# Expert phase: stores of the activation blocks and the spread gate blocks to DRAM issued from the Scalar engine's queue

A Trainium2 kernel in raw Bass, reviewed for correctness before it was run.

## The reference

~~~python
import math
import jax, jax.numpy as jnp
from jax import lax
import numpy as np
D_MODEL = 1024
BATCH = 1
SEQ = 512
DEPTH = 1
DEC_BATCH = 8
DEC_SEQ = 8
PAST_LEN = 4096
PAGE_SIZE = 128
D_MIX = D_MODEL
DN_HEADS = 4
DN_DK = 128
DN_DV = 128
DN_QK = DN_HEADS * DN_DK
DN_V = DN_HEADS * DN_DV
DN_CONV = 4
DN_CHUNK = 64
QKV_DIM = 2 * DN_QK + DN_V
SG_GROUPS = 4
SG_CH = (D_MIX - DN_V) // SG_GROUPS
SG_WIDTH = SG_GROUPS * SG_CH
SG_CHUNK = 128
P_IN = QKV_DIM + DN_V + 2 * DN_HEADS + 2 * SG_WIDTH
MEM_LEN = 256
MEM_HEADS = 4
MEM_HD = D_MODEL // MEM_HEADS
PEER_HEADS = 8
PEER_NKEYS = 128
PEER_NEXP = PEER_NKEYS * PEER_NKEYS
PEER_DKEY = 128
PEER_TOPK = 16
PEER_BLOCK = 128
EPS = 1e-6
kernel_name = 'hymba_deltanet_sgu_peer_step'
F32 = jnp.float32
def _rmsnorm(x, g):
    xf = x.astype(F32)
    y = xf * lax.rsqrt(jnp.mean(xf * xf, axis=-1, keepdims=True) + EPS)
    return (y * g.astype(F32)).astype(x.dtype)
def _layernorm(x, g, b):
    xf = x.astype(F32)
    mu = jnp.mean(xf, axis=-1, keepdims=True)
    var = jnp.mean(jnp.square(xf - mu), axis=-1, keepdims=True)
    y = (xf - mu) * lax.rsqrt(var + EPS)
    return (y * g.astype(F32) + b.astype(F32)).astype(x.dtype)
def _l2norm(x):
    xf = x.astype(F32)
    return xf * lax.rsqrt(jnp.sum(xf * xf, axis=-1, keepdims=True) + EPS)
def _short_conv(x, buf, w):
    T = x.shape[1]
    xx = jnp.concatenate([buf.astype(x.dtype), x], axis=1)
    y = sum(xx[:, j:j + T, :] * w[j] for j in range(DN_CONV))
    return jax.nn.silu(y), xx[:, T:, :]
def _gated_delta(q, k, v, beta, g, S0):
    B, T = q.shape[0], q.shape[1]
    C = min(DN_CHUNK, T)
    n = -(-T // C)
    pad = n * C - T
    def prep(a):
        a = jnp.moveaxis(a.astype(F32), 1, 2)
        a = jnp.pad(a, [(0, 0), (0, 0), (0, pad)] + [(0, 0)] * (a.ndim - 3))
        return a.reshape(a.shape[:2] + (n, C) + a.shape[3:])
    q, k, v, beta, g = prep(q), prep(k), prep(v), prep(beta), prep(g)
    gc = jnp.cumsum(g, axis=-1)
    idx = jnp.arange(C)
    strict = idx[:, None] > idx[None, :]
    causal = idx[:, None] >= idx[None, :]
    diff = gc[..., :, None] - gc[..., None, :]
    kb = k * beta[..., None]
    A = jnp.einsum('bhncd,bhnsd->bhncs', kb, k) * jnp.exp(jnp.where(strict, diff, -jnp.inf))
    u = lax.linalg.triangular_solve(A, v * beta[..., None], left_side=True, lower=True, unit_diagonal=True)
    w = lax.linalg.triangular_solve(A, kb * jnp.exp(gc)[..., None], left_side=True, lower=True, unit_diagonal=True)
    qk = jnp.einsum('bhncd,bhnsd->bhncs', q, k) * jnp.exp(jnp.where(causal, diff, -jnp.inf))
    def step(S, xs):
        qn, kn, un, wn, gn, qkn = xs
        v_new = un - jnp.einsum('bhcd,bhde->bhce', wn, S)
        o = jnp.einsum('bhcd,bhde->bhce', qn * jnp.exp(gn)[..., None], S) + jnp.einsum('bhcs,bhse->bhce', qkn, v_new)
        glast = gn[..., -1]
        S = S * jnp.exp(glast)[..., None, None] + jnp.einsum(
            'bhcd,bhce->bhde', kn * jnp.exp(glast[..., None] - gn)[..., None], v_new)
        return S, o
    xs = tuple(jnp.moveaxis(a, 2, 0) for a in (q, k, u, w, gc, qk))
    S, o = lax.scan(step, S0.astype(F32), xs)
    o = jnp.moveaxis(o, 0, 2).reshape(B, DN_HEADS, n * C, DN_DV)[:, :, :T]
    return jnp.moveaxis(o, 1, 2), S
def _chunk_spatial_mix(v, w, b):
    B, T = v.shape[0], v.shape[1]
    nc = -(-T // SG_CHUNK)
    pad = nc * SG_CHUNK - T
    vp = jnp.pad(v, ((0, 0), (0, pad), (0, 0), (0, 0))).reshape(B, nc, SG_CHUNK, SG_GROUPS, SG_CH)
    tril = jnp.tril(jnp.ones((SG_CHUNK, SG_CHUNK), dtype=bool))
    wm = jnp.where(tril[None], w, jnp.zeros((), w.dtype))
    out = jnp.einsum('gts,bnsgc->bntgc', wm, vp) + b.T[None, None, :, :, None]
    return out.reshape(B, nc * SG_CHUNK, SG_GROUPS, SG_CH)[:, :T]
def _hybrid_mixer(n, S0, c0, w_in, conv_w, a_log, dt_bias, o_norm_g, sg_ln_g, sg_ln_b, sg_w, sg_b, w_out):
    B, T, _ = n.shape
    proj = n @ w_in
    o1 = QKV_DIM
    o2 = o1 + DN_V
    o3 = o2 + DN_HEADS
    o4 = o3 + DN_HEADS
    o5 = o4 + SG_WIDTH
    qkv, z, b_a, a_a, gu, gv = jnp.split(proj, [o1, o2, o3, o4, o5], axis=-1)
    qkv, conv_new = _short_conv(qkv, c0, conv_w)
    q, k, v = jnp.split(qkv, [DN_QK, 2 * DN_QK], axis=-1)
    q = _l2norm(q.reshape(B, T, DN_HEADS, DN_DK)) * (DN_DK ** -0.5)
    k = _l2norm(k.reshape(B, T, DN_HEADS, DN_DK))
    v = v.reshape(B, T, DN_HEADS, DN_DV)
    beta = jax.nn.sigmoid(b_a.astype(F32))
    g = -jnp.exp(a_log.astype(F32)) * jax.nn.softplus(a_a.astype(F32) + dt_bias.astype(F32))
    o, S = _gated_delta(q, k, v, beta, g, S0)
    o = _rmsnorm(o, o_norm_g) * jax.nn.silu(z.reshape(B, T, DN_HEADS, DN_DV).astype(F32))
    o_a = o.reshape(B, T, DN_V).astype(n.dtype)
    u = jax.nn.gelu(gu).reshape(B, T, SG_GROUPS, SG_CH)
    vv = _layernorm(jax.nn.gelu(gv).reshape(B, T, SG_GROUPS, SG_CH), sg_ln_g, sg_ln_b)
    o_b = (u * _chunk_spatial_mix(vv, sg_w, sg_b)).reshape(B, T, SG_WIDTH)
    y = jnp.concatenate([o_a, o_b.astype(n.dtype)], axis=-1) @ w_out
    return y, S, conv_new, vv.reshape(B, T, SG_WIDTH)
def _mem_kv(mem, g, wk, wv):
    m = _rmsnorm(mem, g)
    B, M = mem.shape[0], mem.shape[1]
    return (m @ wk).reshape(B, M, MEM_HEADS, MEM_HD), (m @ wv).reshape(B, M, MEM_HEADS, MEM_HD)
def _mem_attend(n, mk, mv, wq, wo):
    B, T, _ = n.shape
    q = (n @ wq).reshape(B, T, MEM_HEADS, MEM_HD)
    s = jnp.einsum('bthd,bmhd->bhtm', q, mk.astype(q.dtype)).astype(F32) * (MEM_HD ** -0.5)
    p = jax.nn.softmax(s, axis=-1).astype(n.dtype)
    o = jnp.einsum('bhtm,bmhd->bthd', p, mv.astype(n.dtype)).reshape(B, T, D_MODEL)
    return o @ wo
def _peer(n, wq, keys, u_tab, v_tab):
    B, T, D = n.shape
    N = B * T
    x = n.reshape(N, D)
    q = (x @ wq).reshape(N, PEER_HEADS, 2, PEER_DKEY // 2)
    s = jnp.einsum('thpd,hpkd->thpk', q, keys).astype(F32)
    sv, si = lax.top_k(s, PEER_TOPK)
    cand = sv[:, :, 0, :, None] + sv[:, :, 1, None, :]
    cv, ci = lax.top_k(cand.reshape(N, PEER_HEADS, PEER_TOPK * PEER_TOPK), PEER_TOPK)
    i1 = jnp.take_along_axis(si[:, :, 0], ci // PEER_TOPK, axis=-1)
    i2 = jnp.take_along_axis(si[:, :, 1], ci % PEER_TOPK, axis=-1)
    eidx = (i1 * PEER_NKEYS + i2).reshape(N, PEER_HEADS * PEER_TOPK)
    gate = jax.nn.softmax(cv, axis=-1).reshape(N, PEER_HEADS * PEER_TOPK)
    nb = -(-N // PEER_BLOCK)
    pad = nb * PEER_BLOCK - N
    xp = jnp.pad(x, ((0, pad), (0, 0))).reshape(nb, PEER_BLOCK, D)
    ip = jnp.pad(eidx, ((0, pad), (0, 0))).reshape(nb, PEER_BLOCK, -1)
    gp = jnp.pad(gate, ((0, pad), (0, 0))).reshape(nb, PEER_BLOCK, -1)
    def blk(args):
        xb, ib, gb = args
        h = jax.nn.gelu(jnp.einsum('tkd,td->tk', u_tab[ib], xb).astype(F32))
        return jnp.einsum('tk,tkd->td', (gb * h).astype(xb.dtype), v_tab[ib])
    out = lax.map(blk, (xp, ip, gp))
    return out.reshape(nb * PEER_BLOCK, D)[:N].reshape(B, T, D)
def _layer(h, mk, mv, S0, c0, w_in, conv_w, a_log, dt_bias, o_norm_g, sg_ln_g, sg_ln_b, sg_w, sg_b, w_out,
           norm_mix_g, norm_mem_g, w_mq, w_mo, norm_ffn_g, peer_wq, peer_keys, peer_u, peer_v):
    y, S, c, vrows = _hybrid_mixer(_rmsnorm(h, norm_mix_g), S0, c0, w_in, conv_w, a_log, dt_bias, o_norm_g,
                                   sg_ln_g, sg_ln_b, sg_w, sg_b, w_out)
    h = h + y
    h = h + _mem_attend(_rmsnorm(h, norm_mem_g), mk, mv, w_mq, w_mo)
    h = h + _peer(_rmsnorm(h, norm_ffn_g), peer_wq, peer_keys, peer_u, peer_v)
    return h, S, c, vrows
def setup_inputs(seed: int = 0) -> dict:
    key = jax.random.key(seed)
    ks = jax.random.split(key, 30)
    nrm = lambda k, shp, s: jax.random.normal(k, shp, F32) * s
    gain = lambda k, shp: 1.0 + 0.02 * jax.random.normal(k, shp, F32)
    dt = jnp.exp(jax.random.uniform(ks[10], (DEPTH, DN_HEADS), F32, math.log(1e-3), math.log(1e-1)))
    return {
        'x_prompt': nrm(ks[0], (BATCH, SEQ, D_MODEL), 1.0),
        'x_sample': nrm(ks[1], (DEC_BATCH, DEC_SEQ, D_MODEL), 1.0),
        'state_delta': nrm(ks[2], (DEPTH, DEC_BATCH, DN_HEADS, DN_DK, DN_DV), 0.1),
        'state_conv': nrm(ks[3], (DEPTH, DEC_BATCH, DN_CONV - 1, QKV_DIM), 1.0),
        'cache_mem_k': nrm(ks[4], (DEPTH, DEC_BATCH, MEM_LEN, MEM_HEADS, MEM_HD), 1.0),
        'cache_mem_v': nrm(ks[5], (DEPTH, DEC_BATCH, MEM_LEN, MEM_HEADS, MEM_HD), 1.0),
        'mem_prompt': nrm(ks[6], (BATCH, MEM_LEN, D_MODEL), 1.0),
        'w_in': nrm(ks[7], (DEPTH, D_MODEL, P_IN), D_MODEL ** -0.5),
        'conv_w': nrm(ks[8], (DEPTH, DN_CONV, QKV_DIM), DN_CONV ** -0.5),
        'a_log': jnp.log(jax.random.uniform(ks[9], (DEPTH, DN_HEADS), F32, 1.0, 16.0)),
        'dt_bias': dt + jnp.log(-jnp.expm1(-dt)),
        'o_norm_g': gain(ks[11], (DEPTH, DN_DV)),
        'sg_ln_g': gain(ks[12], (DEPTH, SG_GROUPS, SG_CH)),
        'sg_ln_b': nrm(ks[13], (DEPTH, SG_GROUPS, SG_CH), 0.02),
        'sg_w': nrm(ks[14], (DEPTH, SG_GROUPS, SG_CHUNK, SG_CHUNK), 0.5 * SG_CHUNK ** -0.5),
        'sg_b': gain(ks[15], (DEPTH, SG_GROUPS, SG_CHUNK)),
        'w_out': nrm(ks[16], (DEPTH, D_MIX, D_MODEL), D_MIX ** -0.5),
        'norm_mix_g': gain(ks[17], (DEPTH, D_MODEL)),
        'norm_mem_g': gain(ks[18], (DEPTH, D_MODEL)),
        'mem_norm_g': gain(ks[19], (DEPTH, D_MODEL)),
        'w_mq': nrm(ks[20], (DEPTH, D_MODEL, D_MODEL), D_MODEL ** -0.5),
        'w_mk': nrm(ks[21], (DEPTH, D_MODEL, D_MODEL), D_MODEL ** -0.5),
        'w_mv': nrm(ks[22], (DEPTH, D_MODEL, D_MODEL), D_MODEL ** -0.5),
        'w_mo': nrm(ks[23], (DEPTH, D_MODEL, D_MODEL), D_MODEL ** -0.5),
        'norm_ffn_g': gain(ks[24], (DEPTH, D_MODEL)),
        'peer_wq': nrm(ks[25], (DEPTH, D_MODEL, PEER_HEADS * PEER_DKEY), D_MODEL ** -0.5),
        'peer_keys': nrm(ks[26], (DEPTH, PEER_HEADS, 2, PEER_NKEYS, PEER_DKEY // 2), (PEER_DKEY // 2) ** -0.5),
        'peer_u': nrm(ks[27], (DEPTH, PEER_NEXP, D_MODEL), D_MODEL ** -0.5),
        'peer_v': nrm(ks[28], (DEPTH, PEER_NEXP, D_MODEL), (PEER_HEADS * PEER_TOPK) ** -0.5),
        'final_norm_g': gain(ks[29], (D_MODEL,)),
    }
def reference(x_prompt, x_sample, state_delta, state_conv, cache_mem_k, cache_mem_v, mem_prompt,
              w_in, conv_w, a_log, dt_bias, o_norm_g, sg_ln_g, sg_ln_b, sg_w, sg_b, w_out,
              norm_mix_g, norm_mem_g, mem_norm_g, w_mq, w_mk, w_mv, w_mo, norm_ffn_g,
              peer_wq, peer_keys, peer_u, peer_v, final_norm_g):
    hp, hs = x_prompt, x_sample
    Bp = x_prompt.shape[0]
    sd_p, sc_p, mk_p, mv_p, sd_s, sc_s, vr_s = [], [], [], [], [], [], []
    for l in range(DEPTH):
        lw = (w_in[l], conv_w[l], a_log[l], dt_bias[l], o_norm_g[l], sg_ln_g[l], sg_ln_b[l], sg_w[l], sg_b[l],
              w_out[l], norm_mix_g[l], norm_mem_g[l], w_mq[l], w_mo[l], norm_ffn_g[l],
              peer_wq[l], peer_keys[l], peer_u[l], peer_v[l])
        mk, mv = _mem_kv(mem_prompt, mem_norm_g[l], w_mk[l], w_mv[l])
        S0 = jnp.zeros((Bp, DN_HEADS, DN_DK, DN_DV), F32)
        c0 = jnp.zeros((Bp, DN_CONV - 1, QKV_DIM), hp.dtype)
        hp, Sp, cp, _ = _layer(hp, mk, mv, S0, c0, *lw)
        sd_p.append(Sp)
        sc_p.append(cp)
        mk_p.append(mk)
        mv_p.append(mv)
        hs, Ss, cs, vr = _layer(hs, cache_mem_k[l], cache_mem_v[l], state_delta[l], state_conv[l], *lw)
        sd_s.append(Ss)
        sc_s.append(cs)
        vr_s.append(vr)
    y_prompt = _rmsnorm(hp, final_norm_g)
    y_sample = _rmsnorm(hs, final_norm_g)
    state_delta_prompt = jnp.stack(sd_p)
    state_conv_prompt = jnp.stack(sc_p)
    cache_mem_k_prompt = jnp.stack(mk_p)
    cache_mem_v_prompt = jnp.stack(mv_p)
    state_delta_sample = jnp.stack(sd_s)
    state_conv_sample = jnp.stack(sc_s)
    sgu_v_rows_sample = jnp.stack(vr_s)
    return (y_prompt, y_sample, state_delta_prompt, state_conv_prompt, cache_mem_k_prompt, cache_mem_v_prompt,
            state_delta_sample, state_conv_sample, sgu_v_rows_sample)
_drawn_inputs = setup_inputs
def setup_inputs(seed=0):
    import zlib
    import numpy as np
    out = dict(_drawn_inputs(seed))
    spreads = {}
    factors = {'o_norm_g': 6.656,
     'sg_ln_g': 8.145,
     'sg_ln_b': 8.164,
     'sg_b': 6.801,
     'norm_mem_g': 8.0,
     'mem_norm_g': 2.837,
     'norm_ffn_g': 25.225,
     'final_norm_g': 8.577}
    for name, (base, spread) in spreads.items():
        noise = np.random.default_rng([zlib.crc32(name.encode()), seed]).standard_normal(out[name].shape)
        drawn = base * np.exp(spread * noise) if base else spread * noise
        out[name] = __import__('jax').numpy.asarray(drawn.astype(out[name].dtype))
    for name, factor in factors.items():
        out[name] = (out[name] * factor).astype(out[name].dtype)
    return out
~~~

## The kernel before

This version passed the check below.

Parts that the change does not touch are left out, as marked.

~~~python
from contextlib import ExitStack
import numpy as np
import concourse.bass as bass
from concourse import mybir
F32 = mybir.dt.float32
F32R = mybir.dt.float32r
BF16 = mybir.dt.bfloat16
U32 = mybir.dt.uint32
ALU = mybir.AluOpType
ACT = mybir.ActivationFunctionType
AX = mybir.AxisListType.X
P = 128
D = 1024
KT = D // P
SEQ = 512
NB = 8
DS = 8
NS = NB * DS
NT = SEQ + NS
HALF = NT // 2
TILES = [(0, 128), (128, 128), (256, 128), (384, 128), (512, 64)]
H = 4
QKV_TILES = 12
CONV = 4
MEM = 256
NKEY = 128
PH = 8
TOPK = 16
EPS = 1e-6
LEVELS = 7
SAMPLE_LEVELS = 3
C_ID, C_INCL, C_STRICT, C_ONES, C_IOTA, C_LVL = 0, 128, 256, 384, 512, 640
C_INCLS = C_LVL + LEVELS * 128
C_STRICTS = C_INCLS + 64
C_BLKS = C_STRICTS + 64
C_ROWB = C_BLKS + 64
C_COLB = C_ROWB + 8
C_EPS = C_COLB + 512
C_FOLD = C_EPS + 1
C_N = C_FOLD + 64
G_MIX, G_MEM, G_MEMKV, G_FFN, G_FINAL, G_O, G_N = 0, 8, 16, 24, 32, 40, 41
R_ALOG, R_DT, R_LNG, R_LNB, R_SGB, R_N = 0, 4, 8, 520, 1032, 1544
# ... lines 43 to 91 left out
def norm_scale(dve, chain, gains, g0, x, n, rstd, out, roots, normed, follow=None):
    dve.wait_ge(roots, 1)
    chain.after(dve.reciprocal(rstd[:, 0:n], rstd[:, 0:n]))
    for k in range(KT):
        dve.scalar_tensor_tensor(out=out[:, k, 0:n], in0=x[:, k, 0:n], scalar=gains[:, g0 + k:g0 + k + 1],
                                 in1=rstd[:, 0:n], op0=ALU.mult, op1=ALU.mult).then_inc(normed, 1)
        if follow and k >= 2:
            follow(k - 2)
    if follow:
# ... lines 101 to 107 left out
WHOLE = [(0, 0, HALF), (1, HALF, HALF)]
class SplitTiles:
    def __init__(self, nc, ctx, sem, name):
        sb = lambda n, s, dt=F32: ctx.enter_context(nc.sbuf_tensor(name + n, s, dt))
# ... lines 112 to 131 left out
    def products(self, pe, m, ps, slot, xhi, xlo, chunks=WHOLE, parts=None):
        pe.wait_ge(self.low, m + 1)
        for k in range(KT):
            if parts is not None:
                pe.wait_ge(parts, k + 1)
            for n, (w, x) in enumerate(((self.hi, xhi), (self.hi, xlo), (self.lo, xhi))):
                for bank, c, size in chunks:
                    mm = pe.matmul(ps[:, 2 * slot + bank, 0:size], w[:, m % 2, k, :], x[:, k, c:c + size],
                                   start=(k == 0 and n == 0), stop=(k == KT - 1 and n == 2))
        mm.then_inc(self.used, 1)
def split_input_high(act, x, xhi, ready, high):
# ... lines 143 to 149 left out
def mixer_inputs(nc, io, sem, hT, cst, gains, rows, ps, cT, zT, vv, gate):
    with ExitStack() as ctx:
        def sb(name, shape, dt=F32):
            return ctx.enter_context(nc.sbuf_tensor("in_" + name, shape, dt))
# ... lines 154 to 176 left out
        COLS = [i * P for i in range(12)] + [2568 + i * P for i in range(4)] + [2056 + i * P for i in range(4)] \
            + [1536 + i * P for i in range(4)]
        GV, U, Z = 12, 16, 20
        ITEMS = [("tile", 0), ("ab", 0)] + [("tile", m) for m in range(1, 13)]
# ... lines 181 to 243 left out
        def _(act):
# ... lines 245 to 258 left out
            for i, (kind, x) in enumerate(ITEMS):
# ... lines 260 to 285 left out
                else:
                    out, fn = {GV: (zT[:, x % 4], ACT.Gelu_apprx_tanh), U: (cT[:, 12 + x % 4], ACT.Gelu_apprx_tanh),
                               Z: (zT[:, x % 4], ACT.Silu)}[x // 4 * 4]
                    act.activation(in2(out), ps[:, s:s + 2, 0:HALF], fn).then_inc(taken, 1)
                if kind == "tile" and 1 <= x <= QKV_TILES:
                    silu(x - 1)
            act.wait_ge(ln_vars, 1)
# ... lines 293 to 366 left out
def mixer_core(nc, io, sem, cst, gains, rows, ps, cT, zT, vv, gate):
    NTILE = len(TILES)
    with ExitStack() as ctx:
        def sb(name, shape, dt=F32):
            return ctx.enter_context(nc.sbuf_tensor("dl_" + name, shape, dt))
# ... lines 372 to 380 left out
        MT = sb("MT", [P, 5, H, P])
        QK = sb("QK", [P, 5, H, P])
# ... lines 383 to 387 left out
        X = sb("X", [P, 2, H, P])
        R = sb("R", [P, H, P])
        vn = sb("vn", [P, 2, H, P])
        S = sb("S", [P, 2, H, P])
# ... lines 392 to 410 left out
        STEPS = [(l, i) for l in range(LEVELS) for i in range(NTILE) if l < SAMPLE_LEVELS or i < 4]
# ... lines 412 to 716 left out
def mixer_output(nc, io, sem, hT, ps, cT):
    with ExitStack() as ctx:
        ohi = ctx.enter_context(nc.sbuf_tensor("ou_ohi", [P, KT, NT], F32R))
        olo = ctx.enter_context(nc.sbuf_tensor("ou_olo", [P, KT, NT], F32R))
# ... lines 721 to 755 left out
def memory_attention(nc, io, sem, hT, cst, gains, ps):
    SCALE = float(2 * P) ** -0.5
    ident = cst[:, C_ID:C_ID + P]
    MEMORY = 2 * KT
    QUERY = 3 * KT
    RING = 7
    LAST = len(TILES) - 1
    with ExitStack() as ctx:
        def sb(name, shape, dt=F32):
            return ctx.enter_context(nc.sbuf_tensor("at_" + name, shape, dt))
# ... lines 766 to 838 left out
        def _(pe):
# ... lines 840 to 866 left out
            def score(i):
# ... lines 868 to 877 left out
                for b in range(NB):
                    pe.wait_ge(qm_ready, b + 1)
                    pe.wait_ge(cache_loaded[b % RING], 16 * (b // RING + 1))
                    for h in range(4):
                        for e in range(2):
                            mm = pe.matmul(ps[0:n, h // 2, (h % 2) * MEM:(h % 2 + 1) * MEM], qm[:, b % 2, 2 * h + e],
                                           slots[b % RING][:, 2 * h + e, :], start=(b == 0 and h % 2 == 0 and e == 0),
                                           stop=(b == NB - 1 and e == 1), skip_group_check=True)
                    mm.then_inc(cache_used, 1)
            def turn(i):
# ... lines 888 to 896 left out
            def mix(i):
# ... lines 898 to 908 left out
                for b in range(NB):
# ... lines 910 to 913 left out
                    for h in range(4):
                        for m in range(2):
                            mm = pe.matmul(ps[0:NS, 4 + h // 2, (h % 2) * 256:(h % 2 + 1) * 256],
                                           qm[:, b % 2, 2 * h + m], vc[:, m * D + h * 256:m * D + (h + 1) * 256],
                                           start=(b == 0 and h % 2 == 0 and m == 0), stop=(b == NB - 1 and m == 1),
                                           skip_group_check=True)
                    mm.then_inc(cache_used, 1)
# ... lines 921 to 1055 left out
ND = 384
DT = ND // P
G0 = ND
NG = 2 * P
X0 = NT - NG
PICKS = PH * TOPK
SPICKS = PICKS // 2
NPICK = PICKS + SPICKS
LOWEST = -3.0e38
class Gather:
    FIXED = 5
    SLOTS = 7
    def __init__(self, nc, ctx, sem, hT):
        sb = lambda n, s, dt=F32: ctx.enter_context(nc.sbuf_tensor("ga_" + n, s, dt))
# ... lines 1070 to 1080 left out
        self.landed = [sem(f"ga_landed{i}") for i in range(self.SLOTS)]
        self.dots, self.gelus, self.weights, self.summed = (sem("ga_dots"), sem("ga_gelus"), sem("ga_weights"),
                                                            sem("ga_summed"))
    def u(self, n):
# ... lines 1085 to 1097 left out
    def weigh(self, act, n):
        act.wait_ge(self.dots, n + 1)
        act.activation(self.act[:, n:n + 1], self.dot[:, n:n + 1], ACT.Gelu_apprx_tanh).then_inc(self.gelus, 1)
        act.wait_ge(self.gelus, n + 1)
        act.activation(self.weight[:, n:n + 1], self.act[:, n:n + 1], ACT.Copy,
                       scale=self.gate[:, n:n + 1]).then_inc(self.weights, 1)
# ... lines 1104 to 1115 left out
def peer_scores(nc, io, sem, hT, cst, gains, ps, xhi, xlo, scores, gather):
    CHUNKS = 2 * DT + 3
    with ExitStack() as ctx:
        def sb(name, shape, dt=F32):
            return ctx.enter_context(nc.sbuf_tensor("ps_" + name, shape, dt))
# ... lines 1121 to 1156 left out
        def _(pe):
            norm_sums(pe, cst, nT, ps, NT, squares, sums)
            for m in range(KT):
# ... lines 1160 to 1162 left out
                for k in range(KT):
# ... lines 1164 to 1166 left out
                    for n, (w, x, g) in enumerate(((tiles.hi, xhi, ghi), (tiles.hi, xlo, glo), (tiles.lo, xhi, ghi))):
                        pe.matmul(ps[:, 2 * (m % 4), 0:X0], w[:, m % 2, k, :], x[:, k, 0:X0],
                                  start=(k == 0 and n == 0), stop=(k == KT - 1 and n == 2))
                        mm = pe.matmul(ps[:, 2 * (m % 4) + 1, 0:NG], w[:, m % 2, k, :], g[:, k, :],
                                       start=(k == 0 and n == 0), stop=(k == KT - 1 and n == 2))
                mm.then_inc(tiles.used, 1)
            pe.wait_ge(taken, KT)
# ... lines 1174 to 1183 left out
                        if x == 0:
                            pe.wait_ge(q_doubled, 1)
                        pe.matmul(out, qS[:, x, :], kbd[:, x, :], start=True, stop=False)
                        mm = pe.matmul(out, qS[:, 4 + x, :], kbd[:, 4 + x, :], start=False, stop=True)
                mm.then_inc(score_mm, 1)
            pe.wait_ge(score_out, CHUNKS - 1)
            pe.wait_ge(doubled, 1)
            for i in range(2):
                for k in range(KT):
                    mm = pe.transpose(ps[:, 4 + 2 * i + k // 4, (k % 4) * P:(k % 4 + 1) * P],
                                      nS[:, k, :] if i else nT[:, k, G0:G0 + P], ident)
                mm.then_inc(turned, 1)
            pe.wait_ge(turned_out, 2)
            for k in range(KT):
                mm = pe.transpose(ps[:, 6 + k // 4, (k % 4) * P:(k % 4 + 1) * P], hT[:, k, G0:G0 + P], ident)
            mm.then_inc(acc_ready, 1)
        @block.scalar
        def _(act):
            norm_squares(act, hT, nT, squares)
            tiles.split_high(act, 0)
            norm_root(act, cst, ps, NT, rstd, sums, roots)
            tiles.split_high(act, 1)
            for k in range(KT):
                act.wait_ge(normed, k + 1)
                act.copy(xhi[:, k, :], nT[:, k, 0:ND]).then_inc(high, 1)
                act.copy(ghi[:, k, :], nT[:, k, X0:NT]).then_inc(g_high, 1)
            for m in range(KT):
                if m + 2 < KT:
                    tiles.split_high(act, m + 2)
                act.wait_ge(tiles.used, m + 1)
                act.copy(qT[:, m, 0:X0], ps[:, 2 * (m % 4), 0:X0])
                act.copy(qT[:, m, X0:NT], ps[:, 2 * (m % 4) + 1, 0:NG]).then_inc(taken, 1)
            for c in range(CHUNKS):
                act.wait_ge(score_mm, c + 1)
                act.copy(scores[:, 8 * c:8 * c + 8, :].rearrange("p (a x) k -> p a (x k)", a=2),
                         ps[:, 2 * (c % 4):2 * (c % 4) + 2, :]).then_inc(score_out, 1)
        @block.vector
        def _(dve):
            chain = Chain(dve, dve_seq)
            def lows(k):
                dve.wait_ge(high, k + 1)
                dve.tensor_tensor(xlo[:, k, :], nT[:, k, 0:ND], xhi[:, k, :].bitcast(F32), ALU.subtract
                                  ).then_inc(low, 1)
                dve.wait_ge(g_high, k + 1)
                dve.tensor_tensor(glo[:, k, :], nT[:, k, X0:NT], ghi[:, k, :].bitcast(F32), ALU.subtract
                                  ).then_inc(g_low, 1)
            norm_scale(dve, chain, gains, G_FFN, hT, NT, rstd, nT, roots, normed, lows)
            dve.wait_ge(normed, KT)
            dve.tensor_copy(nS[:, :, :].rearrange("p k (a n) -> p k a n", a=2), over(nT[:, :, SEQ:NT], 2, 2)
                            ).then_inc(doubled, 1)
            dve.wait_ge(q_zero, 1)
            dve.wait_ge(taken, KT)
            dve.tensor_copy(qS[:, 0:4, 0:NS], qT[:, 0:4, SEQ:NT])
            dve.tensor_copy(qS[:, 4:8, NS:P], qT[:, 4:8, SEQ:NT]).then_inc(q_doubled, 1)
            for i in range(2):
                dve.wait_ge(turned, i + 1)
                dve.tensor_copy(gather.x[:, i, :], bank_pair(ps, 4 + 2 * i)).then_inc(turned_out, 1)
FIRST_SPREAD = 85
PER_STEP = 3
QUADS = ND // 4
EARLY = 48
LATE = 20
LOOP_PICKS = EARLY + QUADS // PER_STEP + LATE
SLOTS = 72
def pick_step(n):
    if n < EARLY - 2:
        return 20 + 4 * n // 3
    if n < EARLY:
        return FIRST_SPREAD - 1
    if n < LOOP_PICKS - LATE:
        return FIRST_SPREAD + n - EARLY
    return FIRST_SPREAD + QUADS // PER_STEP + (n - LOOP_PICKS + LATE) // 2
def peer_experts(nc, io, sem, cst, ps, xhi, xlo, scores, gather):
    NG_QUADS = 8
    with ExitStack() as ctx:
        def sb(name, shape, dt=F32):
            return ctx.enter_context(nc.sbuf_tensor("ex_" + name, shape, dt))
        u = sb("u", [P, 3, KT, P])
        uhi = sb("uhi", [P, 3, KT, P], F32R)
        ulo = sb("ulo", [P, 3, KT, P], F32R)
        h = sb("h", [P, 2, 2, ND])
        best = sb("best", [P, 16, TOPK])
        where = sb("where", [P, 16, TOPK], U32)
        lookup = sb("lookup", [P, TOPK, PICKS])
        top = sb("top", [P, PH, TOPK])
        topi = sb("topi", [P, PH, TOPK], U32)
        code = sb("code", [P, 3, PICKS], U32)
        power = sb("power", [P, 2, PICKS], U32)
        wheref = sb("wheref", [P, PH, 2, TOPK])
        picks = sb("picks", [P, DT, 3, PICKS])
        drops = sb("drops", [P, DT * PICKS])
        gpick = sb("gpick", [P, 2, PICKS])
        total = sb("total", [P, 2, DT * PH])
        pickT = sb("pickT", [P, 3, ND])
        idle = sb("idle", [P, 2])
        s_flat = scores[:, :, :].rearrange("p c k -> p (c k)")
        spread = [s_flat[:, i * 32 * P:(i + 1) * 32 * P].rearrange("p (e t) -> p e t", t=32) for i in range(2)]
        l_flat = lookup[:, :, :].rearrange("p a j -> p (a j)")
        cand = l_flat[:, 0:PH * SLOTS].rearrange("p (h c) -> p h c", h=PH)
        quads = [l_flat[:, 0:1024], l_flat[:, 1024:2048], s_flat[:, 64 * P:72 * P]]
        hot = [x.rearrange("p (i t k) -> p i t k", i=2, t=4) for x in quads]
        u_loaded = [sem(f"ex_u_loaded{i}") for i in range(3)]
        high, low, products, gelus = sem("ex_high"), sem("ex_low"), sem("ex_products"), sem("ex_gelus")
        h_stored = [sem(f"ex_h_stored{i}") for i in range(2)]
        seq, chosen, dropped, exps, gated = (sem("ex_seq"), sem("ex_chosen"), sem("ex_dropped"), sem("ex_exps"),
                                             sem("ex_gated"))
        turned, turned_out = sem("ex_turned"), sem("ex_turned_out")
        hots, scaled, spread_mm, spread_out, spread_stored = (sem("ex_hots"), sem("ex_scaled"), sem("ex_spread_mm"),
                                                              sem("ex_spread_out"), sem("ex_spread_stored"))
        ident = cst[:, C_ID:C_ID + P]
        block = ctx.enter_context(nc.Block())
        @block.sync
        def _(sp):
            for j in range(2):
                sp.dma_start(u[:, j], io["uT"][j]).then_inc(u_loaded[j], 16)
            for j in range(NKEY):
                if j + 2 < NKEY:
                    if j >= 1:
                        sp.wait_ge(low, j)
                    sp.dma_start(u[:, (j + 2) % 3], io["uT"][j + 2]).then_inc(u_loaded[(j + 2) % 3], 16)
                if j % 2 == 0 and j:
                    sp.wait_ge(gelus, j)
                    c = (j // 2 - 1) % 2
                    sp.dma_start(io["acts"][(j - 2) // 4, :, 2 * c:2 * c + 2, :], h[:, c]).then_inc(h_stored[c], 16)
                for g in range(ND // 32):
                    if j == FIRST_SPREAD + NG_QUADS * (g + 1) // PER_STEP:
                        sp.wait_ge(spread_out, NG_QUADS * (g + 1))
                        sp.dma_start(io["gates"][g], spread[g % 2]).then_inc(spread_stored, 16)
            sp.wait_ge(gelus, NKEY)
            sp.dma_start(io["acts"][NKEY // 4 - 1, :, 2:4, :], h[:, 1]).then_inc(h_stored[1], 16)
            for c in range(2):
                sp.wait_ge(h_stored[c], 16 * (NKEY // 4))
            sp.wait_ge(spread_stored, 16 * (ND // 32))
        @block.gpsimd
        def _(pool):
            def rest(j):
                pool.wait_ge(high, j + 1)
                if j >= 3:
                    pool.wait_ge(products, j - 2)
                pool.tensor_tensor(ulo[:, j % 3], u[:, j % 3], uhi[:, j % 3].bitcast(F32), ALU.subtract
                                   ).then_inc(low, 1)
            at = {}
            for n in range(LOOP_PICKS + 4):
                before = n - gather.SLOTS
                step = 13 if before < 0 else pick_step(min(before + 2, LOOP_PICKS - 1)) + 1
                at.setdefault(min(step, NKEY), []).append(n)
            rest(0)
            rest(1)
            for j in range(NKEY + 1):
                if j + 2 < NKEY:
                    rest(j + 2)
                for n in at.get(j, []):
                    if n == 0:
                        pool.wait_ge(chosen, 1)
                    elif n == PICKS:
                        pool.wait_ge(chosen, 2)
                    gather.fetch(pool, io, n)
        @block.scalar
        def _(act):
            def first(j):
                act.wait_ge(u_loaded[j % 3], 16 * (j // 3 + 1))
                if j >= 3:
                    act.wait_ge(products, j - 2)
                act.copy(uhi[:, j % 3], u[:, j % 3]).then_inc(high, 1)
            def scale(q):
                act.wait_ge(hots, q + 1)
                for t in range(4):
                    ins = act.activation(hot[q % 3][:, 1, t], hot[q % 3][:, 1, t], ACT.Copy,
                                         scale=pickT[:, 2, 4 * q + t:4 * q + t + 1])
                ins.then_inc(scaled, 1)
            def evict(q):
                g = q // NG_QUADS
                act.wait_ge(spread_mm, q + 1)
                if q % NG_QUADS == 0 and g >= 2:
                    act.wait_ge(spread_stored, 16 * (g - 1))
                c = 4 * (q % NG_QUADS)
                act.copy(spread[g % 2][:, :, c:c + 4], ps[:, 2 + q % 2, :].rearrange("p (t e) -> p e t", t=4)
                         ).then_inc(spread_out, 1)
            at = {}
            for n in range(LOOP_PICKS):
                at.setdefault(pick_step(n), []).append(n)
            first(0)
            first(1)
            for j in range(NKEY + 1):
                if j >= 1:
                    act.wait_ge(products, j)
                    c = (j - 1) // 2 % 2
                    if (j - 1) % 2 == 0 and j - 1 >= 4:
                        act.wait_ge(h_stored[c], 16 * ((j - 1) // 4))
                    act.activation(h[:, c, (j - 1) % 2], ps[:, (j - 1) % 2, 0:ND], ACT.Gelu_apprx_tanh
                                   ).then_inc(gelus, 1)
                if j + 2 < NKEY:
                    first(j + 2)
                if j == pick_step(0) - 1:
                    act.wait_ge(dropped, 1)
                    act.activation(gather.gate[:, :], gather.gate[:, :], ACT.Exp).then_inc(exps, 1)
                if j == FIRST_SPREAD - 2:
                    act.wait_ge(dropped, 2)
                    act.activation(drops[:, :], drops[:, :], ACT.Exp).then_inc(exps, 1)
                if j == FIRST_SPREAD:
                    scale(0)
                    scale(1)
                for x in range(PER_STEP):
                    q = PER_STEP * (j - FIRST_SPREAD) + x
                    if 0 < q <= QUADS:
                        evict(q - 1)
                    if 0 <= q < QUADS - 2:
                        scale(q + 2)
                for n in at.get(j, []):
                    gather.weigh(act, n)
        @block.tensor
        def _(pe):
            def quad(q):
                pe.wait_ge(scaled, q + 1)
                if q >= 2:
                    pe.wait_ge(spread_out, q - 1)
                for t in range(4):
                    mm = pe.matmul(ps[:, 2 + q % 2, t * P:(t + 1) * P], hot[q % 3][:, 0, t], hot[q % 3][:, 1, t],
                                   start=True, stop=True)
                mm.then_inc(spread_mm, 1)
            for j in range(NKEY):
                if j == FIRST_SPREAD:
                    pe.wait_ge(gated, 2)
                    for t in range(DT):
                        if t >= 2:
                            pe.wait_ge(turned_out, t - 1)
                        for q in range(3):
                            mm = pe.transpose(ps[:, 2 + t % 2, q * P:(q + 1) * P], picks[:, t, q, :], ident)
                        mm.then_inc(turned, 1)
                    pe.wait_ge(turned_out, DT)
                pe.wait_ge(low, j + 1)
                if j >= 2:
                    pe.wait_ge(gelus, j - 1)
                for k in range(KT):
                    for n, (w, x) in enumerate(((uhi, xhi), (uhi, xlo), (ulo, xhi))):
                        mm = pe.matmul(ps[:, j % 2, 0:ND], w[:, j % 3, k, :], x[:, k, :],
                                       start=(k == 0 and n == 0), stop=(k == KT - 1 and n == 2))
                    if k == KT - 1:
                        mm.then_inc(products, 1)
                    x = PER_STEP * (j - FIRST_SPREAD) + k // 2
                    if k in (1, 3, 5) and 0 <= x < QUADS:
                        quad(x)
        @block.vector
        def _(dve):
            done = 0
            dve.memset(idle[:, :], 0.0)
            def after(ins, search=False):
                nonlocal done
                done += 1
                ins.then_inc(seq, 1)
                dve.wait_ge(seq, done)
                if search:
                    dve.tensor_copy(idle[:, 0:1], idle[:, 1:2])
            iota = cst[:, C_IOTA:C_IOTA + P]
            x3 = bank_pair(ps, 4)
            acc = bank_pair(ps, 6)
            def pick(n):
                gather.product(dve, n, x3)
                if n >= 2:
                    gather.add(dve, n - 2, acc)
            def select(row, nh, drop, out, between):
                s = scores[:, row:row + 2 * nh, :]
                nj = nh * TOPK
                for c in range(2 * nh):
                    ins = dve.max(best[:, c, 0:8], s[:, c, :])
                after(ins, True)
                between(0)
                for c in range(2 * nh):
                    ins = dve.max_index(where[:, c, 0:8], best[:, c, 0:8], s[:, c, :])
                after(ins, True)
                for c in range(2 * nh):
                    ins = dve.match_replace(s[:, c, :], best[:, c, 0:8], s[:, c, :], LOWEST)
                after(ins, True)
                between(1)
                for c in range(2 * nh):
                    ins = dve.max(best[:, c, 8:16], s[:, c, :])
                after(ins, True)
                between(2)
                for c in range(2 * nh):
                    ins = dve.max_index(where[:, c, 8:16], best[:, c, 8:16], s[:, c, :])
                after(ins, True)
                b4 = best[:, 0:2 * nh, :].rearrange("p (h q) a -> p h q a", q=2)
                dve.memset(cand[:, 0:nh, 65:SLOTS], LOWEST)
                for a0, na, nb, c0 in ((0, 1, 16, 0), (1, 2, 8, 16), (3, 4, 4, 32), (7, 8, 2, 48), (15, 1, 1, 64)):
                    ins = dve.tensor_tensor(cand[:, 0:nh, c0:c0 + na * nb].rearrange("p h (a b) -> p h a b", a=na),
                                            last(b4[:, :, 0, a0:a0 + na].unsqueeze(3), nb),
                                            over(b4[:, :, 1, 0:nb], 2, na), ALU.add)
                after(ins)
                between(3)
                for c in range(nh):
                    ins = dve.max(top[:, c, 0:8], cand[:, c, :])
                after(ins, True)
                for c in range(nh):
                    ins = dve.max_index(topi[:, c, 0:8], top[:, c, 0:8], cand[:, c, :])
                after(ins, True)
                for c in range(nh):
                    ins = dve.match_replace(cand[:, c, :], top[:, c, 0:8], cand[:, c, :], LOWEST)
                after(ins, True)
                between(4)
                for c in range(nh):
                    ins = dve.max(top[:, c, 8:16], cand[:, c, :])
                after(ins, True)
                for c in range(nh):
                    ins = dve.max_index(topi[:, c, 8:16], top[:, c, 8:16], cand[:, c, :])
                after(ins, True)
                between(5)
                dve.tensor_tensor(drop, top[:, 0:nh, :], last(top[:, 0:nh, 0:1], TOPK), ALU.subtract)
                flat = topi[:, 0:nh, :].rearrange("p h a -> p (h a)")
                c3, p2 = code[:, :, 0:nj], power[:, :, 0:nj]
                dve.tensor_scalar(c3[:, 0], flat, TOPK - 1, TOPK, ALU.bitwise_and, ALU.bitwise_or)
                after(dve.tensor_scalar(c3[:, 1], flat, 4, None, ALU.logical_shift_right))
                dve.tensor_scalar(p2[:, 0], c3[:, 1], 127, None, ALU.add)
                after(dve.tensor_scalar(p2[:, 1], c3[:, 1], -1.0, 127.0, ALU.mult, ALU.add))
                after(dve.tensor_scalar(p2, p2, 23, None, ALU.logical_shift_left))
                after(dve.tensor_tensor(c3[:, 2], c3[:, 0], p2[:, 0].bitcast(F32), ALU.mult))
                dve.tensor_scalar(c3[:, 0], c3[:, 2], 4, None, ALU.logical_shift_right)
                after(dve.tensor_scalar(c3[:, 1], c3[:, 2], TOPK - 1, None, ALU.bitwise_and))
                dve.tensor_copy(p2[:, 0].bitcast(F32), c3[:, 0])
                after(dve.tensor_tensor(p2[:, 1].bitcast(F32), c3[:, 1], p2[:, 1].bitcast(F32), ALU.mult))
                dve.tensor_copy(wheref[:, 0:nh], where[:, 0:2 * nh, :].rearrange("p (h q) a -> p h q a", q=2))
                eq = l_flat[:, 0:nj * TOPK].rearrange("p (j a) -> p j a", a=TOPK)
                e4 = eq.rearrange("p (h j) a -> p h j a", h=nh)
                for q in range(2):
                    after(dve.tensor_tensor(eq, last(p2[:, q].bitcast(F32).unsqueeze(2), TOPK),
                                            over(cst[:, C_IOTA + 1 - q:C_IOTA + 1 - q + TOPK], 1, nj), ALU.is_equal))
                    after(dve.tensor_tensor(e4, e4, over(wheref[:, 0:nh, q, :], 2, TOPK), ALU.mult))
                    after(dve.tensor_reduce(out[:, q, 0:nj], eq, AX, ALU.add))
                    between(6 + q)
            def nothing(i):
# ... lines 1513 to 1528 left out
            def between(t, i):
                if t == 0 and i == 0:
                    g = heads(gather.gate[:, :])
                    norm_gates(g, NPICK // TOPK, g, 1)
# ... lines 1533 to 1552 left out
            dve.wait_ge(turned_out, DT)
            for q in range(QUADS):
                if q >= 3:
                    dve.wait_ge(spread_mm, q - 2)
                dve.tensor_tensor(hot[q % 3][:, 0], over(iota, 1, 4), last(pickT[:, 0, 4 * q:4 * q + 4].unsqueeze(2), P),
                                  ALU.is_equal)
                dve.tensor_tensor(hot[q % 3][:, 1], over(iota, 1, 4), last(pickT[:, 1, 4 * q:4 * q + 4].unsqueeze(2), P),
                                  ALU.is_equal).then_inc(hots, 1)
                if q % PER_STEP == PER_STEP - 1:
                    pick(EARLY + q // PER_STEP)
            for n in range(LOOP_PICKS - LATE, LOOP_PICKS):
                pick(n)
            for n in range(LOOP_PICKS - 2, LOOP_PICKS):
                gather.add(dve, n, acc)
def peer_output(nc, io, sem, cst, ps, gather):
    GROUPS = NKEY // 4
    HC = ND + NS
    with ExitStack() as ctx:
        def sb(name, shape, dt=F32):
            return ctx.enter_context(nc.sbuf_tensor("po_" + name, shape, dt))
        v = sb("v", [P, 4, D])
        vhi = sb("vhi", [P, 4, D], F32R)
        vlo = sb("vlo", [P, 4, D], F32R)
        w = sb("w", [P, 2, 4, ND])
        g_sb = sb("g", [P, 2, ND // 32, 4, 32])
        whi = sb("whi", [P, 2, 4, ND], F32R)
        wlo = sb("wlo", [P, 2, 4, ND], F32R)
        acc_s = sb("acc_s", [P, D])
        hC = sb("hC", [P, KT, HC])
# ... lines 1582 to 1595 left out
        v_dram = io["peer_v"].rearrange("(p e) d -> p e d", p=P)
        g_dram = io["gates"].rearrange("k p e t -> p k e t")
        TAIL = NPICK - LOOP_PICKS
        pick_of = [None] * NKEY
        for n in range(TAIL):
            pick_of[4 * (n // 3) + n % 3] = LOOP_PICKS + n
        ADD_H = 16
        DONE3 = next(e for e in range(NKEY) if pick_of[e] == PICKS + 2) + 2
        ORDER = [3, 0, 1, 2, 4]
# ... lines 1605 to 1608 left out
        def _(sp):
# ... lines 1610 to 1613 left out
            def load_w(q):
                if q >= 2:
                    sp.wait_ge(w_low, q - 1)
                sp.dma_start(w[:, q % 2], io["acts"][q]).then_inc(hg_loaded[q % 2], 16)
                sp.dma_start(g_sb[:, q % 2], g_dram[:, :, 4 * q:4 * q + 4, :]).then_inc(gg_loaded[q % 2], 16)
            load_w(0)
            load_v(0)
            load_v(2)
            load_w(1)
            sp.dma_start(hC[:, :, 0:ND], io["saved"][:, :, 0:ND]).then_inc(h_loaded, 16)
            sp.dma_start(hC[:, :, ND:HC], io["saved"][:, :, SEQ:NT]).then_inc(h_loaded, 16)
            sp.dma_start(gain[:, :], io["final_g"].partition_broadcast(P)).then_inc(gain_loaded, 16)
            for e in range(NKEY):
                if e % 2 == 0 and e + 4 < NKEY:
                    load_v(e + 4)
                if e % 4 == 0 and e // 4 + 2 < GROUPS:
                    load_w(e // 4 + 2)
            for i in range(5):
# ... lines 1632 to 1651 left out
        def _(act):
# ... lines 1653 to 1666 left out
            for e in range(NKEY):
                if e + 3 < NKEY:
                    first(e + 3)
                if e % 4 == 1 and e // 4 + 1 < GROUPS:
                    first_w(e // 4 + 1)
                if e and pick_of[e - 1] is not None:
                    gather.weigh(act, pick_of[e - 1])
                if e == DONE3 + 2:
# ... lines 1675 to 1678 left out
        def _(pe):
            for e in range(NKEY):
# ... lines 1681 to 1683 left out
                for t in range(DT):
                    for n, (x, y) in enumerate(((whi, vhi), (whi, vlo), (wlo, vhi))):
                        for a in range(2):
                            mm = pe.matmul(ps[:, 2 * t + a, :], x[:, s, e % 4, t * P:(t + 1) * P],
                                           y[:, e % 4, a * 512:(a + 1) * 512], start=(e == 0 and n == 0),
                                           stop=(e == NKEY - 1 and n == 2), skip_group_check=True)
                    if e == NKEY - 1:
                        mm.then_inc(whole, 1)
# ... lines 1692 to 1701 left out
            for a in range(2):
                pe.matmul(ps[0:NS, 6 + a, :], cst[:, C_FOLD:C_FOLD + NS], acc_s[:, a * 512:(a + 1) * 512],
                          start=True, stop=False, skip_group_check=True)
                for k in range(4):
                    mm = pe.matmul(ps[0:NS, 6 + a, k * P:(k + 1) * P], hC[:, 4 * a + k, ND:HC], ident,
                                   start=False, stop=True, skip_group_check=True)
            mm.then_inc(whole, 1)
        @block.vector
        def _(dve):
# ... lines 1711 to 1738 left out
            for e in range(NKEY):
                if e % 4 == 0 and e // 4 + 1 < GROUPS:
                    weigh(e // 4 + 1)
                if e + 3 < NKEY:
                    rest(e + 3)
                if e % 4 == 2 and e // 4 + 1 < GROUPS:
                    rest_w(e // 4 + 1)
                n = pick_of[e]
# ... lines 1747 to 1757 left out
def build(nc, io):
    with ExitStack() as ctx:
        def sb(name, shape, dt=F32):
            return ctx.enter_context(nc.sbuf_tensor(name, shape, dt))
        held = []
        def sem(name):
            held.append(nc.alloc_semaphore(name=name))
# ... lines 1765 to 1769 left out
        ps = ctx.enter_context(nc.psum_tensor("ps", [P, 8, 512], F32))
# ... lines 1771 to 1773 left out
        with ExitStack() as mixer:
            rows = mixer.enter_context(nc.sbuf_tensor("rows", [P, R_N], F32))
            cT = mixer.enter_context(nc.sbuf_tensor("cT", [P, 16, NT], F32))
            zT = mixer.enter_context(nc.sbuf_tensor("zT", [P, H, NT], F32))
            vv = mixer.enter_context(nc.sbuf_tensor("vv", [P, 5, 512], F32))
            gate = mixer.enter_context(nc.sbuf_tensor("gate", [P, 5, 8], F32))
# ... lines 1780 to 1785 left out
        with ExitStack() as peer:
            gather = Gather(nc, peer, sem, hT)
            with ExitStack() as dense:
                xhi = dense.enter_context(nc.sbuf_tensor("xhi", [P, KT, ND], F32R))
                xlo = dense.enter_context(nc.sbuf_tensor("xlo", [P, KT, ND], F32R))
                scores = dense.enter_context(nc.sbuf_tensor("scores", [P, 16 * DT + 24, NKEY], F32))
# ... lines 1792 to 1827 left out
OUTPUTS = {
# ... lines 1829 to 1831 left out
def make(nc, x):
    arrays = layouts(x)
    io = {n: nc.dram_tensor("in_" + n, list(a.shape), F32, kind="ExternalInput").ap() for n, a in arrays.items()}
    io |= {n: nc.dram_tensor("out_" + n, list(s), F32, kind="ExternalOutput").ap() for n, s in OUTPUTS.items()}
    io["acts"] = nc.dram_tensor("acts", [NKEY // 4, P, 4, ND], F32, kind="Internal").ap()
    io["gates"] = nc.dram_tensor("gates", [ND // 32, P, P, 32], F32, kind="Internal").ap()
    io["saved"] = nc.dram_tensor("saved", [P, KT, NT], F32, kind="Internal").ap()
# ... lines 1839 to 1861 left out
~~~

## The change

The change takes the stores of `io["acts"]` and `io["gates"]` out of the Sync engine's loop in `peer_experts` and issues them from the Scalar engine. That engine already produces both buffers (`h` and `spread`) and already waits on their reuse semaphores. The Sync loop is left with only the `uT` prefetch, so a weight load no longer queues behind a wait for a GELU or a gate eviction. Sync keeps the final completion waits, so the next phase still starts after every store has landed.

~~~diff
--- before.py
+++ after.py
@@ -1300,18 +1300,8 @@
                 if j + 2 < NKEY:
                     if j >= 1:
                         sp.wait_ge(low, j)
                     sp.dma_start(u[:, (j + 2) % 3], io["uT"][j + 2]).then_inc(u_loaded[(j + 2) % 3], 16)
-                if j % 2 == 0 and j:
-                    sp.wait_ge(gelus, j)
-                    c = (j // 2 - 1) % 2
-                    sp.dma_start(io["acts"][(j - 2) // 4, :, 2 * c:2 * c + 2, :], h[:, c]).then_inc(h_stored[c], 16)
-                for g in range(ND // 32):
-                    if j == FIRST_SPREAD + NG_QUADS * (g + 1) // PER_STEP:
-                        sp.wait_ge(spread_out, NG_QUADS * (g + 1))
-                        sp.dma_start(io["gates"][g], spread[g % 2]).then_inc(spread_stored, 16)
-            sp.wait_ge(gelus, NKEY)
-            sp.dma_start(io["acts"][NKEY // 4 - 1, :, 2:4, :], h[:, 1]).then_inc(h_stored[1], 16)
             for c in range(2):
                 sp.wait_ge(h_stored[c], 16 * (NKEY // 4))
             sp.wait_ge(spread_stored, 16 * (ND // 32))
         @block.gpsimd
@@ -1373,8 +1363,12 @@
                     act.activation(h[:, c, (j - 1) % 2], ps[:, (j - 1) % 2, 0:ND], ACT.Gelu_apprx_tanh
                                    ).then_inc(gelus, 1)
                 if j + 2 < NKEY:
                     first(j + 2)
+                if j % 2 == 0 and j:
+                    act.wait_ge(gelus, j)
+                    c = (j // 2 - 1) % 2
+                    act.dma_start(io["acts"][(j - 2) // 4, :, 2 * c:2 * c + 2, :], h[:, c]).then_inc(h_stored[c], 16)
                 if j == pick_step(0) - 1:
                     act.wait_ge(dropped, 1)
                     act.activation(gather.gate[:, :], gather.gate[:, :], ACT.Exp).then_inc(exps, 1)
                 if j == FIRST_SPREAD - 2:
@@ -1388,8 +1382,12 @@
                     if 0 < q <= QUADS:
                         evict(q - 1)
                     if 0 <= q < QUADS - 2:
                         scale(q + 2)
+                    if q > 0 and q % NG_QUADS == 0 and q <= QUADS:
+                        g = q // NG_QUADS - 1
+                        act.wait_ge(spread_out, q)
+                        act.dma_start(io["gates"][g], spread[g % 2]).then_inc(spread_stored, 16)
                 for n in at.get(j, []):
                     gather.weigh(act, n)
         @block.tensor
         def _(pe):
~~~

## The check

The check is the build for the chip, then a run in the instruction-level simulator with its race detector on. The run must end, and the outputs must be finite and agree with the reference within bounds. The ways it can end:

A. it passes
B. a data race: two accesses to the same memory (SBUF, PSUM or DRAM) that nothing orders, a PSUM bank conflict among them
C. a semaphore race: a wait that different increments can meet, or an increment or clear that is not ordered with a wait and can change what the wait sees
D. deadlock or hang: instructions wait on each other for ever, whether the build finds the cycle, the simulator stops, or the run times out
E. NaN or inf turns up in an output or on the way
F. wrong values: finite, but they differ from the reference by more than the check allows
G. a read of memory that was never written or still holds another tile's data, or an access out of bounds
H. the build refuses the kernel: no space, an operand or instruction that the hardware rules do not allow, or a check of the builder such as low-precision accumulation
I. the chip stops the program with an error

## The review, before the run

**`h` and `acts`, counts and indices.** Scalar runs `for j in range(NKEY + 1)`, so even `j` from 2 to 128 gives 64 stores.
- At `j = 128`, `c = (64 - 1) % 2 = 1` and the row is `126 // 4 = 31`. This is the store that used to stand after Sync's loop, so its deletion loses nothing.
- `c = 0` is stored at 2, 6, …, 126 and `c = 1` at 4, 8, …, 128. That is 32 stores each, or 512 counts, which matches Sync's `sp.wait_ge(h_stored[c], 16 * (NKEY // 4))`.

**`h`, write before store.** By step `j` Scalar has issued `j` GELUs, each with `.then_inc(gelus, 1)`. `act.wait_ge(gelus, j)` therefore holds the DMA until both halves of `h[:, c]` are complete. The wait is on Scalar's own earlier work and cannot block for ever. Program order alone would not be enough, but the semaphore is there.

**`h`, reuse.** At `j = 5` the GELU writes `h[:, 0]` after `h_stored[0] >= 16`, and that store went out at `j = 2`. At `j = 9` it needs 32, from the stores at 2 and 6. The store of slot `c` in the next round always comes after this wait in Scalar's program. Each `h_stored` semaphore thus has one DMA in flight at most.

**`spread` and `gates`, counts.** `q = 3 * (j - 85) + x`, and `evict(q - 1)` brings `spread_out` to `q` before the new test.
- The stores go out at `q = 8, 16, …, 96`, which is 12 stores with `g = 0..11`.
- `q = 96` falls at `j = 117, x = 0`, inside the loop.
- Twelve stores give 192, which is Sync's `16 * (ND // 32)`.
- `act.wait_ge(spread_out, q)` waits for the eviction that completes the block.

**`spread`, reuse.** `evict(8g)` for `g >= 2` waits `spread_stored >= 16 * (g - 1)`, so it needs the stores of groups 0 to `g - 2`. All of them were issued earlier on the same engine; for `g = 2`, group 0 went out at `q = 8` and the wait comes at `q = 17`. No cycle arises.

**Least trusted place.** `spread_stored` serves two slots. Group `g - 1` is issued just before the wait for group `g - 2`, so two DMAs can share the semaphore. The Trainium skill's page on DMA says that early engine completions of a later transfer can fill the count of an earlier one.

The old code shared the semaphore in the same way. Sync issued group `g - 1` after `spread_out >= 8g`. That version passed with both stores on one queue, and after the change both are still on one queue. Likely, then: The hazard on silicon is inherited, and the check should judge it as before.

**`u` prefetch without the removed waits.** The load into `u[:, (j + 2) % 3]` still waits `low >= j`. `rest(j - 1)` increments `low` after waiting for `high`, so both Scalar's and GpSimd's reads of tile `j - 1` are done. Each `u_loaded` semaphore has one load in flight. The removed `gelus` and `spread_out` waits on Sync protected only the stores.

**DRAM order into `peer_output`.** Sync waits for all of `h_stored` and `spread_stored` before its block ends, and the same engine issues `load_w`. `h` and `spread` also cannot be released while still being read.

**Aliasing and names.** `spread` covers columns 0 to `64 * P` of `s_flat`, and the third `quads` buffer starts at `64 * P`, so `scale(q + 2)` between the eviction and the store touches other bytes. `c` is recomputed before each use, `evict` has its own `c` and `g`, and `h` is not shadowed.

**Build.** These are plain fp32 copies with 128 partitions outermost and matching shapes. Scalar is a hardware-DGE issuer and no cast or accumulate is asked of it, and no buffer or semaphore was added.

**PSUM and numerics.** Neither is touched; PE's waits on `gelus` and `spread_out` still see the same increments.

Chances: A 93%, B 2%, C 2%, D 1%, E 0.3%, F 0.7%, G 0.4%, H 0.5%, I 0.1%.

Forecast: A.

## The result

The version failed with a semaphore race.

~~~text
SemaphoreRace: Activation (I-9124) waits for semaphore $158 ex_spread_stored >= 16, which can be met by Activation (I-9031) (incremented it to 16) and also by Activation (I-9121) (incremented it to 32): on hardware the wait may pass after either.
~~~

## The repair

A later version passed the same check. Against the failing version:

~~~diff
--- before.py
+++ after.py
@@ -1282,34 +1282,35 @@
         cand = l_flat[:, 0:PH * SLOTS].rearrange("p (h c) -> p h c", h=PH)
         quads = [l_flat[:, 0:1024], l_flat[:, 1024:2048], s_flat[:, 64 * P:72 * P]]
         hot = [x.rearrange("p (i t k) -> p i t k", i=2, t=4) for x in quads]
         u_loaded = [sem(f"ex_u_loaded{i}") for i in range(3)]
         high, low, products, gelus = sem("ex_high"), sem("ex_low"), sem("ex_products"), sem("ex_gelus")
         h_stored = [sem(f"ex_h_stored{i}") for i in range(2)]
         seq, chosen, dropped, exps, gated = (sem("ex_seq"), sem("ex_chosen"), sem("ex_dropped"), sem("ex_exps"),
                                              sem("ex_gated"))
         turned, turned_out = sem("ex_turned"), sem("ex_turned_out")
-        hots, scaled, spread_mm, spread_out, spread_stored = (sem("ex_hots"), sem("ex_scaled"), sem("ex_spread_mm"),
-                                                              sem("ex_spread_out"), sem("ex_spread_stored"))
+        hots, scaled, spread_mm, spread_out = (sem("ex_hots"), sem("ex_scaled"), sem("ex_spread_mm"),
+                                               sem("ex_spread_out"))
+        spread_stored = [sem(f"ex_spread_stored{i}") for i in range(2)]
         ident = cst[:, C_ID:C_ID + P]
         block = ctx.enter_context(nc.Block())
         @block.sync
         def _(sp):
             for j in range(2):
                 sp.dma_start(u[:, j], io["uT"][j]).then_inc(u_loaded[j], 16)
             for j in range(NKEY):
                 if j + 2 < NKEY:
                     if j >= 1:
                         sp.wait_ge(low, j)
                     sp.dma_start(u[:, (j + 2) % 3], io["uT"][j + 2]).then_inc(u_loaded[(j + 2) % 3], 16)
             for c in range(2):
                 sp.wait_ge(h_stored[c], 16 * (NKEY // 4))
-            sp.wait_ge(spread_stored, 16 * (ND // 32))
+                sp.wait_ge(spread_stored[c], 16 * (ND // 64))
         @block.gpsimd
         def _(pool):
             def rest(j):
                 pool.wait_ge(high, j + 1)
                 if j >= 3:
                     pool.wait_ge(products, j - 2)
                 pool.tensor_tensor(ulo[:, j % 3], u[:, j % 3], uhi[:, j % 3].bitcast(F32), ALU.subtract
                                    ).then_inc(low, 1)
             at = {}
@@ -1339,19 +1340,19 @@
                 act.wait_ge(hots, q + 1)
                 for t in range(4):
                     ins = act.activation(hot[q % 3][:, 1, t], hot[q % 3][:, 1, t], ACT.Copy,
                                          scale=pickT[:, 2, 4 * q + t:4 * q + t + 1])
                 ins.then_inc(scaled, 1)
             def evict(q):
                 g = q // NG_QUADS
                 act.wait_ge(spread_mm, q + 1)
                 if q % NG_QUADS == 0 and g >= 2:
-                    act.wait_ge(spread_stored, 16 * (g - 1))
+                    act.wait_ge(spread_stored[g % 2], 16 * (g // 2))
                 c = 4 * (q % NG_QUADS)
                 act.copy(spread[g % 2][:, :, c:c + 4], ps[:, 2 + q % 2, :].rearrange("p (t e) -> p e t", t=4)
                          ).then_inc(spread_out, 1)
             at = {}
             for n in range(LOOP_PICKS):
                 at.setdefault(pick_step(n), []).append(n)
             first(0)
             first(1)
             for j in range(NKEY + 1):
@@ -1380,19 +1381,19 @@
                 for x in range(PER_STEP):
                     q = PER_STEP * (j - FIRST_SPREAD) + x
                     if 0 < q <= QUADS:
                         evict(q - 1)
                     if 0 <= q < QUADS - 2:
                         scale(q + 2)
                     if q > 0 and q % NG_QUADS == 0 and q <= QUADS:
                         g = q // NG_QUADS - 1
                         act.wait_ge(spread_out, q)
-                        act.dma_start(io["gates"][g], spread[g % 2]).then_inc(spread_stored, 16)
+                        act.dma_start(io["gates"][g], spread[g % 2]).then_inc(spread_stored[g % 2], 16)
                 for n in at.get(j, []):
                     gather.weigh(act, n)
         @block.tensor
         def _(pe):
             def quad(q):
                 pe.wait_ge(scaled, q + 1)
                 if q >= 2:
                     pe.wait_ge(spread_out, q - 1)
                 for t in range(4):
~~~

## Why

**Fault.** One semaphore, `spread_stored`, counts the stores of both `spread` slots, and the change places a later store ahead of a wait meant for an earlier one. The lines are `act.dma_start(io["gates"][g], spread[g % 2]).then_inc(spread_stored, 16)` and, in `evict`, `act.wait_ge(spread_stored, 16 * (g - 1))`.

**The trip in the message.** A threshold of 16 means `16 * (g - 1) = 16`, so `g = 2`. That is `evict(16)`, which must not overwrite `spread[0]` until the store of group 0 is done. Scalar's program order, with `q = 3 * (j - 85) + x`, is:
- `q = 8` (`j = 87`, `x = 2`): the store of group 0 is issued.
- `q = 16` (`j = 90`, `x = 1`): `evict(15)`, `scale(18)`, then the store of group 1 is issued.
- `q = 17` (`j = 90`, `x = 2`): `evict(16)` waits for `spread_mm`, then for `spread_stored >= 16`.

Only two stores come before that wait. I-9031, which took the count to 16, is therefore the store of group 0, and I-9121, which took it to 32, is that of group 1. The wait needs only the first. Both are already issued and nothing has established that the first has landed, so the increments of either can help to meet the threshold. This is what the message says.

The shape repeats for `g = 2` to `g = 11`: `g` stores issued, `16 * g` counts due, and a threshold of `16 * (g - 1)`. The message names the first of these ten waits.

**Repair.** `spread_stored` becomes one semaphore per slot. The lines that matter are its list definition, `.then_inc(spread_stored[g % 2], 16)` and `act.wait_ge(spread_stored[g % 2], 16 * (g // 2))`.
- At `g = 2` the wait asks slot 0 for 16, and only group 0 has been issued on slot 0. Group 2's store comes at `q = 24`, after the wait.
- At `g = 11` it asks slot 1 for 80, and groups 1, 3, 5, 7 and 9 have been issued: exactly 80.

Every wait now needs all the counts issued on its semaphore, and each semaphore has at most one store in flight. This is a cure, because the count can no longer be filled by the wrong transfer. The pattern is the one `h_stored` already had.

`sp.wait_ge(spread_stored[c], 16 * (ND // 64))` follows from the split: six stores a slot, 96 counts each. The old final wait for 192 needed all twelve stores and was not ambiguous. The separate tuple for the other semaphores is only rewriting. The stores of `acts` moved to Scalar, and the removal of Sync's stores, stay in the passing version.

**Not settled.** The version before the change shared the semaphore in the same way and passed. There Sync issued group 1 after `sp.wait_ge(spread_out, NG_QUADS * (g + 1))`, and no printed line orders that issue against Scalar's wait in `evict(16)`. After the change the issue precedes the wait in Scalar's own program. For `evict(16)` that is a visible difference, but it is not a full account: in the old code Sync issued group 3 at `j = 95`, before the load of tile 98 that Scalar's `first(98)` waits for ahead of `evict(32)`, and that wait (48 of 64 counts) was not reported either. How the detector chooses which increments can meet a wait is not shown, so why it stayed silent earlier is open.

## On a chip

Yes, it could do harm: the Trainium skill's DMA page says that two DMAs in flight on one semaphore can fill each other's counts, because each DMA engine posts its own increment, so `evict(16)` could overwrite `spread[0]` while part of group 0's store is still reading it and put wrong gates into `io["gates"][0]`. Group 0's store has eight quads of head start, so whether the two really overlap on a chip is not shown (not run).

## The review in hindsight

The review named the cause and chose another letter. Its "Least trusted place" states that `spread_stored` serves two slots, that "Group `g - 1` is issued just before the wait for group `g - 2`", and that early completions of one transfer can fill the count of the other. It then gave C 2%.

The step that went wrong is "The hazard on silicon is inherited, and the check should judge it as before." It assumed that an earlier pass carries over because "after the change both are still on one queue". Sharing a queue does not fix the order in which two transfers complete. For `evict(16)`, one thing that moved is the place of group 1's store relative to the wait: formerly on Sync, unordered with Scalar's wait, and now ahead of it on Scalar.

The code shows this without a run. At `q = 16` the store is issued, and at `q = 17` `evict(16)` asks for 16 of 32 outstanding counts. The reuse paragraph counted the same trip ("group 0 went out at `q = 8` and the wait comes at `q = 17`") but only to rule out a cycle. The counts for `h_stored`, the final waits and the prefetch were right.

## What to carry to other kernels

For every wait on a DMA semaphore, add up the increments that any engine may already have issued on it at that point. If the sum exceeds the threshold, a later transfer may help to meet the wait, so give each buffer slot its own semaphore and check that each then has at most one transfer in flight. When a DMA moves to another engine, redo this count against every wait on its semaphore: a pass of the earlier version does not show that the sharing was sound.
